# A change to a kernel

A Trainium2 kernel in Tile. Each change is traced through the code before it is run; then its result is given, and at the end why.

## The inputs

From the reference program:

~~~python
D_MODEL = 1024
BATCH = 1
SEQ = 512
DEPTH = 1
CTX_LEN = 256
GRID_W = 64
ROPE_BASE = 10000.0
NORM_EPS = 1e-6
DA_HEADS = 4
DA_QK_DIM = 64
DA_V_DIM = 2 * DA_QK_DIM
DA_WIDTH = DA_HEADS * DA_V_DIM
Q_BLOCK = 128
GLA_HEADS = 4
GLA_K_DIM = 64
GLA_V_DIM = 128
GLA_WIDTH = GLA_HEADS * GLA_V_DIM
GLA_GATE_RANK = 16
GLA_GATE_TAU = 16.0
GLA_CHUNK = 64
MIX_WIDTH = DA_WIDTH + GLA_WIDTH
IN_PROJ_SIZES = (DA_HEADS * 2 * DA_QK_DIM, DA_HEADS * 2 * DA_QK_DIM, DA_WIDTH,
                 GLA_HEADS * GLA_K_DIM, GLA_HEADS * GLA_K_DIM, GLA_WIDTH, GLA_WIDTH,
                 GLA_GATE_RANK, GLA_GATE_RANK)
IN_PROJ_DIM = sum(IN_PROJ_SIZES)
N_GROUPS = 4
EXPERTS_PER_GROUP = 8
N_EXPERTS = N_GROUPS * EXPERTS_PER_GROUP
TOP_K = 2
EXPERT_HIDDEN = 512
DISPATCH_BLOCK = 128
DEPTH_2 = 2
D_FF = 2816
FFN_RES_SCALE = 0.5
A_HEADS = 8
A_HEAD_DIM = 64
A_PATTERNS = ((128, 1), (512, 4), (2048, 16))
A_BLOCK = 128
B_HEADS = 4
B_HEAD_DIM = 128
B_CONV = 4
B_CHUNK = 64
C_GROUPS = 4
def setup_inputs(seed=0):
    out = dict(first_inputs(seed))
    for name, value in second_inputs(seed + 1).items():
        if name != "x":
            out[name + "_2"] = value
    return out
def setup_inputs(seed=0):
    import zlib
    import numpy as np
    out = dict(_drawn_inputs(seed))
    spreads = {}
    factors = {'norm_mix_g': 3.892,
     'da_lambda': 6.947,
     'da_subln_g': 36.155,
     'gla_gate_b': 3.247,
     'gla_norm_g': 8.0,
     'router_group_b': 44.168,
     'router_expert_b': 29.824,
     'odd_conv_b_2': 3.826,
     'odd_d_skip_2': 9.578,
     'norm_ffn_g': 8.0}
    for name, (base, spread) in spreads.items():
        noise = np.random.default_rng([zlib.crc32(name.encode()), seed]).standard_normal(out[name].shape)
        drawn = base * np.exp(spread * noise) if base else spread * noise
        out[name] = jnp.asarray(drawn.astype(out[name].dtype))
    for name, factor in factors.items():
        out[name] = (out[name] * factor).astype(out[name].dtype)
    return out
~~~

## The kernel

This version passes the check below. Parts that the changes do not touch are left out, as marked.

~~~python
from contextlib import ExitStack
import concourse.bass as bass
import concourse.tile as tile
from concourse import mybir
F32 = mybir.dt.float32
F32R = mybir.dt.float32r
I32 = mybir.dt.int32
AF = mybir.ActivationFunctionType
OP = mybir.AluOpType
AX = mybir.AxisListType
PSUM = bass.MemoryType.PSUM
EPS = 1e-6
D = 1024
KD = D // 128
T = 512
NT = T // 128
NCONST = {}
def const_array():
# ... lines 19 to 37 left out
    for k, v in parts.items():
        NCONST[k] = (n, n + v.shape[1])
        n += v.shape[1]
        arrs.append(v.astype(np.float32))
    return np.ascontiguousarray(np.concatenate(arrs, axis=1))
class Env:
    def __init__(self, ctx, tc, cst, wbufs, whbufs, heap):
        self.tc = tc
        self.nc = tc.nc
        self.const = ctx.enter_context(tc.tile_pool(name="const", bufs=1))
        self.dram = ctx.enter_context(tc.tile_pool(name="dram", bufs=1, space=bass.MemoryType.DRAM))
        words = heap * 512 + wbufs * 2048 + whbufs * 1024
        at = (self.nc.sbuf_base + 31) // 32 * 32
        self.nc.alloc_sbuf_tensor("arena", [128, words], F32)
        self.arena = at
# ... lines 53 to 60 left out
        self.free_at = {i: 0 for i in range(heap)}
        self.clock = 0
        self.held = {}
        self.low = heap
        self.zone = 16
        self.tmp = ctx.enter_context(tc.tile_pool(name="tmp", bufs=3))
        self.ps = ctx.enter_context(tc.tile_pool(name="ps", bufs=1, space=PSUM))
        self.banks(mm=range(0, 4), aux=range(4, 8))
        self.cst = self.const.tile([128, cst.shape[1]], F32, name="cst")
# ... lines 70 to 76 left out
    def place(self, name, words, dt, at):
        self.nname += 1
        return self.nc.alloc_sbuf_tensor_at(f"{name}_{self.nname}", [128, words], dt, offset=self.arena + 4 * at).ap()
    def g(self, name, dt=F32, n=1):
        best = None
# ... lines 82 to 88 stand in the diff
        i = best[1]
        for k in range(n):
            del self.free_at[i + k]
        self.low = min(self.low, len(self.free_at))
        ap = self.place(name, n * 512, dt, i * 512)
        self.held[id(ap)] = (ap, i, n, name)
        return ap
    def free(self, *aps):
        self.clock += 1
        for ap in aps:
            _, i, n, _ = self.held.pop(id(ap))
            for k in range(n):
                self.free_at[i + k] = self.clock
    def small(self, shape, name, dt=F32, bufs=2):
        return self.tmp.tile(shape, dt, name=name, bufs=bufs)
# ... lines 104 to 119 left out
    def cols(self, name, rows):
        n = rows.shape[0]
        out = self.const.tile([128, n], F32, name=name)
        for r0 in range(0, n, 128):
            m = min(128, n - r0)
            t = self.tmp.tile([128, 128], F32, tag="colr", name="colr", bufs=2)
            self.nc.sync.dma_start(t[:m], rows[r0:r0 + m])
            p = self.aux()
            self.nc.tensor.transpose(p[:, :m], t[:m, :], self.ident[:m, :m])
            self.nc.vector.tensor_copy(out[:, r0:r0 + m], p[:, :m])
        return out
    def banks(self, **sets):
        self.sets = {k: list(v) for k, v in sets.items()}
    def bank(self, which="mm"):
        s = self.sets[which]
        s.append(s.pop(0))
        return self.ps.tile([128, 512], F32, tag=f"b{s[-1]}", name="bank", bufs=1)
    def aux(self):
        return self.bank("aux")
    def split(self, hi, lo, src):
        self.nc.scalar.copy(hi, src)
# ... lines 141 to 146 stand in the diff
    def less_raw(self):
        self.ring = [o for o in self.ring if o not in self.himore]
    def used_w(self, *views):
        for v in views:
            for i, (w, ap) in enumerate(self.lent):
                if w is v:
                    self.free(ap)
                    del self.lent[i]
                    break
    def load_w(self, src, kt, w):
# ... lines 157 to 159 left out
        else:
            o = self.ring.pop(0)
            self.ring.append(o)
        v, r = (self.place("raw", kt * w, t, o).rearrange("p (k f) -> p k f", k=kt) for t in (F32, F32R))
        if ap is not None:
            self.lent.append((v, ap))
        self.nc.sync.dma_start(v, src.rearrange("(k p) f -> p k f", p=128))
        return v, r
    def load_split(self, src, kt, w, pw=None):
        v, lov = self.load_w(src, kt, w)
        pieces = {}
        pw = pw or min(w, 128 if kt == 8 else 512)
        pk = min(kt, 1024 // pw)
        for c in range(0, w, pw):
            for k in range(0, kt, pk):
                kn = min(pk, kt - k)
                cn = min(pw, w - c)
                self.hiring.append(self.hiring.pop(0))
                h = self.place("whi", kn * cn, F32R, self.hiring[-1]).rearrange("p (k f) -> p k f", k=kn)
                self.nc.scalar.copy(h, v[:, k:k + kn, c:c + cn])
                self.nc.vector.tensor_tensor(lov[:, k:k + kn, c:c + cn], v[:, k:k + kn, c:c + cn], h,
                                             op=OP.subtract)
                pieces[k // pk, c // pw] = h
# ... lines 183 to 188 stand in the diff
        for i, (ah, al, bh, bl) in enumerate(pairs):
            self.nc.tensor.matmul(out, ah, bh, start=i == 0, stop=False)
            self.nc.tensor.matmul(out, ah, bl, start=False, stop=False)
            self.nc.tensor.matmul(out, al, bh, start=False, stop=i == n - 1)
    def rstd(self, out, ssum, n, scale=1.0):
        k = 1.0 / (scale * scale)
        self.nc.scalar.activation(out, ssum, AF.Sqrt, bias=self.eps_col(EPS * k), scale=k / n)
        self.nc.vector.reciprocal(out, out)
    def eps_col(self, v):
        if v not in self._eps:
            t = self.const.tile([128, 1], F32, name=f"eps{len(self._eps)}")
# ... lines 200 to 220 left out
    def transpose(self, out, in_):
        self.nc.tensor.transpose(out, in_, self.ident)
    def norm_rows(self, src, gain=None):
        nc = self.nc
        ss = self.tmp.tile([128, 1], F32, name="n_ss")
        rs = self.tmp.tile([128, 1], F32, name="n_rs")
        xn = self.g("xn", n=2)
        nc.scalar.activation(xn, src, AF.Square, accum_out=ss)
        self.rstd(rs, ss, D)
        if gain is None:
            nc.vector.tensor_scalar(xn, src, rs, None, op0=OP.mult)
        else:
            nc.vector.scalar_tensor_tensor(xn, src, rs, gain, op0=OP.mult, op1=OP.mult)
        return xn
    def new_x(self):
        return self.g("xh", F32R, 8), self.g("xl", F32R, 8)
    def norm_to_T(self, src, t, gain, xh, xl):
        nc = self.nc
        xn = self.norm_rows(src, gain)
        xh, xl = (v.rearrange("p (k t) -> p k t", k=KD) for v in (xh, xl))
        tt = slice(t * 128, (t + 1) * 128)
        for q in range(KD // 4):
            kk = slice(q * 4, q * 4 + 4)
# ... lines 244 to 247 left out
            self.split(xh[:, kk, tt], xl[:, kk, tt], pv)
        self.free(xn)
    def add_norm(self, h, y, gain, scale=1.0):
        nc = self.nc
        ss = self.tmp.tile([128, 2], F32, name="a_ss")
        rs = self.tmp.tile([128, 1], F32, name="a_rs")
# ... lines 254 to 265 left out
GROUPS = ((0, 8), (8, 8), (16, 6))
def halves(first):
    return ((0, 256), (256, 512)) if first else ((0, 512),)
def proj_T(E, w, c0, xh, xl, evac, first=False):
    at = E.load_split(w[:, c0:c0 + 256], KD, 256)
    banks = [E.bank(), E.bank()]
    for a, b in halves(first):
        for m in range(2):
            E.mm3(banks[m][:, a:b], [at(k, m * 128, m * 128 + 128) + (xh[:, k, a:b], xl[:, k, a:b])
                                     for k in range(KD)])
    for m in range(2):
        evac(m, banks[m])
def proj_T1(E, w, c0, xh, xl):
    at = E.load_split(w[:, c0:c0 + 128], KD, 128)
    bank = E.bank()
    E.mm3(bank, [at(k, 0, 128) + (xh[:, k, :], xl[:, k, :]) for k in range(KD)])
    return bank
def proj_tok(E, w, c0, xh, xl, evac):
    at = E.load_split(w[:, c0:c0 + 256], KD, 256, pw=256)
    for i in range(NT // 2):
        bank = E.bank()
# ... lines 287 to 290 left out
def conv4(E, bank, col, bias=0.0):
    nc = E.nc
    cv = E.g("cv")
    nc.scalar.activation(cv, bank, AF.Identity, scale=col(3))
    for s in (1, 2, 3):
        nc.vector.scalar_tensor_tensor(cv[:, s:], bank[:, :T - s], col(3 - s), cv[:, s:], op0=OP.mult, op1=OP.add)
    nc.scalar.activation(cv, cv, AF.Silu, bias=bias)
# ... lines 298 to 302 left out
    nc.scalar.activation(t, t, AF.Exp, scale=-1.0)
    nc.scalar.activation(t, t, AF.Ln, bias=E.eps_col(1.0))
    nc.vector.scalar_tensor_tensor(out, x, 0.0, t, op0=OP.max, op1=OP.add)
def ffn(E, xh_, xl_, wg, wu, wd, y, done):
    nc = E.nc
    xh, xl = (t.rearrange("p (k t) -> p k t", k=KD) for t in (xh_, xl_))
    for gi, (k0, kg) in enumerate(GROUPS):
        acts = []
        for cc in range(kg // 2):
            c0 = (k0 + 2 * cc) * 128
            g = E.load_split(wg[:, c0:c0 + 256], KD, 256)
            u = E.load_split(wu[:, c0:c0 + 256], KD, 256)
            banks = [(E.bank(), E.bank()) for m in range(2)]
# ... lines 316 to 330 left out
        last = gi == len(GROUPS) - 1
        if last:
            E.free(xh_, xl_)
        ch = {}
# ... lines 335 to 361 left out
def blk(t, i):
    return t[:, i * 128:(i + 1) * 128]
def tiles4(t):
    return t.rearrange("p (a b) -> p a b", a=4)
class Even:
    def __init__(self, E, a, xh, xl):
        self.E, self.xh_, self.xl_ = E, xh, xl
        self.xh, self.xl = (t.rearrange("p (k t) -> p k t", k=KD) for t in (xh, xl))
        self.w, self.wout = a["even_w_in"], a["even_w_out"]
        self.a = a
    def scalars(self):
        E, nc, a = self.E, self.E.nc, self.a
# ... lines 374 to 376 left out
        bank = proj_T1(E, self.w, 3592 - 128, self.xh, self.xl)
        raw = E.g("raw")
# ... lines 379 to 390 left out
        nc.vector.tensor_tensor(g, g, alog.unsqueeze(1).to_broadcast(sh), op=OP.mult)
# ... lines 392 to 407 left out
        E, nc = self.E, self.E.nc
# ... lines 409 to 418 left out
        E, nc = self.E, self.E.nc
# ... lines 420 to 429 left out
    def prep(self, h, q, k, v):
        E, nc = self.E, self.E.nc
# ... lines 432 to 435 left out
        sc = E.small([128, 3, NT], "dsc", bufs=2)
# ... lines 437 to 524 left out
        E, nc = self.E, self.E.nc
# ... lines 526 to 528 left out
        S = st3(0, 1)
        nc.gpsimd.memset(S, 0.0)
        o = [E.g("od") for i in range(2)]
        po = None
# ... lines 533 to 568 left out
        E, nc = self.E, self.E.nc
# ... lines 570 to 578 left out
        E, nc = self.E, self.E.nc
# ... lines 580 to 607 left out
        E, nc = self.E, self.E.nc
# ... lines 609 to 619 left out
    def attention(self, j, qa, ka, va):
        E, nc = self.E, self.E.nc
        lnc = E.c("lnc")
        for m in range(2):
            pts = []
            for e in range(2):
                es = slice(e * 64, e * 64 + 64)
                b0, b1, b2 = E.aux(), E.aux(), E.aux()
                where = {0: (b0, 0), 1: (b1, 0), 2: (b2, 0), 3: (b1, 384)}
                for qt in range(NT):
# ... lines 630 to 635 left out
                    mx = E.small([128, 1], "d_mx", bufs=4)
                    nc.vector.tensor_reduce(mx, p, axis=AX.X, op=OP.max, negate=True)
                    den = E.small([128, 1], "d_den", bufs=4)
# ... lines 639 to 652 left out
            for jt in range(NT):
                for e in range(2):
                    c0 = (jt % 2) * 256 + (2 * m + e) * 64
# ... lines 656 to 664 left out
        E = self.E
# ... lines 666 to 684 left out
def out_proj(E, w, o, y, done):
    ch = [E.load_split(w[k * 128:(k + 2) * 128, :], 2, D, pw=512) for k in range(0, 8, 2)]
# ... lines 687 to 701 left out
class Odd:
    def __init__(self, E, a, xh, xl):
        self.E, self.xh_, self.xl_ = E, xh, xl
        self.xh, self.xl = (t.rearrange("p (k t) -> p k t", k=KD) for t in (xh, xl))
        self.a, self.w = a, a["odd_w_in"]
    def scalars(self):
        E, nc, a = self.E, self.E.nc, self.a
# ... lines 709 to 720 left out
        bank = proj_T1(E, self.w, 5152 - 128, self.xh, self.xl)
        raw = E.g("raw")
# ... lines 723 to 732 left out
        nc.scalar.activation(av, av, AF.Exp, scale=-1.0)
        nc.scalar.activation(av, av, AF.Ln, bias=E.eps_col(1.0))
        nc.vector.scalar_tensor_tensor(self.dt, x, 0.0, av, op0=OP.max, op1=OP.add)
        nc.vector.tensor_tensor(av, self.dt, alog.unsqueeze(1).to_broadcast(sh), op=OP.mult)
# ... lines 737 to 756 left out
        bank = proj_T1(self.E, self.w, c0, self.xh, self.xl)
        return conv4(self.E, bank, lambda k: cw[:, k * 24 + i:k * 24 + i + 1], cb[:, i:i + 1])
    def group_BC(self, g):
        E, nc = self.E, self.E.nc
# ... lines 761 to 775 left out
        E, nc = self.E, self.E.nc
# ... lines 777 to 797 left out
    def quad(self, q, BC, x, z, y):
        E, nc = self.E, self.E.nc
# ... lines 800 to 804 left out
        S = None
        sring = E.g("ostate")
        sr = [sring[:, 0:256], sring[:, 256:512]]
        for i in range(2):
# ... lines 809 to 839 left out
            for a in range(2):
# ... lines 841 to 848 left out
                if t < NT - 1:
# ... lines 850 to 859 left out
                    S = Sn
# ... lines 861 to 876 left out
    def group_out(self, g, y, acc, done):
        E, nc = self.E, self.E.nc
        gw = E.g("gw")
        src = self.a["odd_out_norm_w"]
        nc.sync.dma_start(gw, bass.AP(tensor=src.tensor, offset=src.offset + g * 512, ap=[[0, 128], [1, 512]]))
        w = self.a["odd_w_out"]
        ch = [E.load_split(w[g * 512:(g + 1) * 512, c * 512:(c + 1) * 512], 4, 512) for c in range(2)]
        for t in range(NT):
# ... lines 885 to 895 left out
            E.split(oh, ol, p)
            for c in range(2):
                pb = E.bank()
                E.mm3(pb, [(blk(oh, k), blk(ol, k)) + ch[c](k, 0, 512) for k in range(4)])
                if g == 0:
                    acc[t, c] = E.g("y")
                    nc.scalar.copy(acc[t, c], pb)
# ... lines 903 to 909 left out
        E = self.E
# ... lines 911 to 930 left out
L = 256
LC = L // 128
def rope_tables():
# ... lines 934 to 936 left out
    t = np.arange(T)
# ... lines 938 to 941 left out
    return np.ascontiguousarray(np.concatenate([np.cos(ang), np.sin(ang) * sign], axis=1).astype(np.float32))
class Mixer1:
    def __init__(self, E, a):
        self.E, self.a, self.w = E, a, a["w_in"]
    def mod_start(self):
        E, nc, a = self.E, self.E.nc, self.a
        t = E.g("crow")
        nc.sync.dma_start(t[0:8, 0:128], a["c"].rearrange("a (k p) -> (a k) p", p=128))
        nc.sync.dma_start(t[8:16, 0:128], a["c_ctx"].rearrange("(k p) -> k p", p=128))
        p = E.aux()
        nc.tensor.transpose(p[:, 0:16], t[:16, 0:128], E.ident[:16, :16])
        E.free(t)
        self.sT = E.const.tile([128, KD, 32], F32, name="sT")
# ... lines 955 to 960 stand in the diff
        E, nc = self.E, self.E.nc
        bank = E.bank()
        for k in range(KD):
            w, _ = E.load_w(self.a["w_ada"][k * 128:(k + 1) * 128, r * 2048:(r + 1) * 2048], 1, 2048)
            for j in range(4):
                nc.tensor.matmul(bank[32 * j:32 * j + 32, :], self.sT[:, k, :], w[:, 0, j * 512:(j + 1) * 512],
                                 start=k == 0, stop=k == KD - 1)
        m = E.g("modrow")
        nc.scalar.copy(m, bank)
        p = E.aux()
        for b in range(4):
            E.transpose(blk(p, b), blk(m, b))
        for row in range(2):
            src = p.rearrange("p (b j x) -> p j b x", b=4, j=4)[:, :, :, row]
            nc.vector.tensor_tensor(self.mc[:, r * 16:(r + 1) * 16, row].rearrange("p (j b) -> p j b", j=4), src,
                                    self.bada[:, r * 16:(r + 1) * 16].rearrange("p (j b) -> p j b", j=4), op=OP.add)
        return m
    def gate_rows(self, m, r, j0):
        E, nc = self.E, self.E.nc
        gt = E.g("gt", n=2)
        src = self.a["b_ada"]
        nc.sync.dma_start(gt, bass.AP(tensor=src.tensor, offset=src.offset + r * 2048 + j0 * 512,
                                      ap=[[0, 128], [1, 1024]]))
        for i in range(2):
            j = j0 + i
            p = E.aux()
# ... lines 987 to 1023 stand in the diff
                bank = E.bank()
                E.mm3(bank, [at(k, *ms) + (self.xh[:, k, :], self.xl[:, k, :]) for k in range(KD)])
                lat(m, bank)
            if ctx is not None:
                bank = E.bank()
                E.mm3(bank[:, :L], [at(k, *ms) + (self.ch[:, k, :], self.cl[:, k, :]) for k in range(KD)])
                ctx(m, bank[:, :L])
    def proj_tok(self, c0, func, ctx):
        E = self.E
        at = E.load_split(self.w[:, c0:c0 + 256], KD, 256, pw=256)
        for i in range(3 if ctx else 2):
            xh, xl = (self.ch, self.cl) if i == 2 else (self.xh, self.xl)
            bank = E.bank()
            for j in range(2):
                t = j if i == 2 else 2 * i + j
                tt = slice(t * 128, (t + 1) * 128)
                E.mm3(bank[:, j * 256:(j + 1) * 256], [(xh[:, k, tt], xl[:, k, tt]) + at(k, 0, 256)
                                                       for k in range(KD)])
            func(i, bank)
    def copy_to(self, dst, name, func=None):
        E = self.E
        def f(i, bank):
            t = E.g(name)
            if func is None:
                E.nc.scalar.copy(t[:, :bank.shape[1]], bank)
            else:
                E.nc.scalar.activation(t, bank, func)
            dst.append(t)
# ... lines 1052 to 1058 stand in the diff
            nc.sync.dma_start(self.w2[96 + 16 * d:112 + 16 * d, d * 256:(d + 1) * 256], a["gla_gate_w2"][d])
# ... lines 1060 to 1067 stand in the diff
        self.gv = []
        for j in range(2):
            v = []
            self.proj_tok(2048 + j * 256, self.copy_to(v, "gv"), True)
            self.gv.append(v)
        def qevac(m, bank):
            t = E.g("gq")
            nc.scalar.mul(t, bank, 0.125)
            self.ql.append(t)
        self.proj_T(1536, 256, qevac, None)
    def gv_at(self, tile, h):
        i, j = (2, tile) if tile < LC else divmod(tile - LC, 2)
        return self.gv[h // 2][i][:, j * 256 + (h % 2) * 128:j * 256 + (h % 2) * 128 + 128]
    def gla_dir(self, d, o):
        E, nc = self.E, self.E.nc
        NA = LC + NT
        tri = E.c("bup" if d == 0 else "blo")
        gs = []
        for i in range(NA // 2):
            p = E.aux()
            for j in range(2):
                t = 2 * i + j
                nc.tensor.matmul(p[:, j * 256:(j + 1) * 256], self.lr[96:128, t * 128:(t + 1) * 128],
                                 self.w2[96:128, d * 256:(d + 1) * 256], start=True, stop=True)
            x, l = E.g("gx"), E.g("gl")
            nc.vector.tensor_tensor(x.rearrange("p (a f) -> p a f", a=2), p.rearrange("p (a f) -> p a f", a=2),
                                    self.gb[:, d * 256:(d + 1) * 256].unsqueeze(1).to_broadcast([128, 2, 256]), op=OP.add)
            nc.scalar.activation(l, x, AF.Abs)
            nc.scalar.activation(l, l, AF.Exp, scale=-1.0)
            nc.scalar.activation(l, l, AF.Ln, bias=E.eps_col(1.0))
            nc.vector.scalar_tensor_tensor(x, x, 0.0, l, op0=OP.min, op1=OP.subtract)
            E.free(l)
            gs.append(x)
        ebl = E.small([128, 2, 12], "ebl")
        edge = 63 if d == 0 else 0
        for ft in range(2):
            sc = []
            banks = []
            for part, n, t0 in ((0, LC, 0), (1, NT, LC)):
                p = E.aux()
                for t in range(n):
                    tt = t0 + t
                    c0 = (tt % 2) * 256 + ft * 128
                    nc.tensor.matmul(blk(p, t), gs[tt // 2][:, c0:c0 + 128], tri, start=True, stop=True)
                banks.append((p, n * 128, part))
            last = E.small([128, 12], "blast")
            kt = E.g("kend", n=2)
            for p, w, part in banks:
                nch = w // 64
                c0 = 0 if part == 0 else 4
                bv = p[:, :w].rearrange("p (c i) -> p c i", i=64)
                nc.vector.tensor_scalar(last[:, c0:c0 + nch], bv[:, :, edge], 1.0 / 16, None, op0=OP.mult)
                ke = E.g("ke")
                kev = ke[:, :w].rearrange("p (c i) -> p c i", i=64)
                nc.vector.scalar_tensor_tensor(kev, bv, -1.0 / 16, last[:, c0:c0 + nch].unsqueeze(2).to_broadcast(
                    [128, nch, 64]), op0=OP.mult, op1=OP.add)
                nc.scalar.activation(ke[:, :w], ke[:, :w], AF.Exp)
                src = self.kc[:, ft * L:(ft + 1) * L] if part == 0 else self.kl[ft]
                nc.gpsimd.tensor_tensor(ke[:, :w], ke[:, :w], src, op=OP.mult)
# ... lines 1127 to 1129 left out
                o0 = 0 if part == 0 else L
                nc.scalar.copy(kt[:, o0:o0 + w], pt[:, :w])
                E.free(ke)
                if part == 1:
# ... lines 1134 to 1139 left out
                    for e in range(2):
                        es = slice(e * 64, e * 64 + 64)
                        ps = E.aux()
# ... lines 1143 to 1153 left out
    def gla_states(self, d, ft, kt, ebl, qd, sc, o):
        E, nc = self.E, self.E.nc
# ... lines 1156 to 1158 left out
        S = blk(gst, 3)
        nc.gpsimd.memset(S, 0.0)
        for i in range(0, 11, 4):
            ps = (E.aux(), E.aux())
            steps = range(i, min(i + 4, 11))
            for i2 in steps:
                c = order[i2]
                t, r = c // 2, (c % 2) * 64
                rs = slice(r, r + 64)
                for e in range(2):
                    es = slice(e * 64, e * 64 + 64)
                    nc.tensor.matmul(blk(ps[c % 2], (i2 - i) // 2)[es, :], kt[rs, t * 128 + e * 64:t * 128 + e * 64 + 64],
                                     self.gv_at(t, 2 * ft + e)[rs, :], start=True, stop=True)
            for i2 in steps:
# ... lines 1173 to 1179 left out
                S = Sn
        E.free(kt, gst)
        for e in range(2):
            es = slice(e * 64, e * 64 + 64)
            p = E.aux()
            for t in range(NT):
                nc.tensor.matmul(blk(p, t), blk(sc[e], t), self.gv_at(LC + t, 2 * ft + e), start=True, stop=False)
                for r in range(2):
                    rs = slice(r * 64, r * 64 + 64)
# ... lines 1189 to 1197 left out
        E.free(qd, hs, *sc)
    def gla_finish(self, o):
        E, nc, a = self.E, self.E.nc, self.a
        gr = []
        for j in range(2):
            z = []
            self.proj_tok(2560 + j * 256, self.copy_to(z, "gr", AF.Silu), False)
            gr.append(z)
        gcol = self.gcols[:, 1:2]
        oh = []
        for h in range(4):
            ss = E.small([128, 4], "g_ss")
            sq = E.g("sq")
            nc.gpsimd.tensor_tensor(sq, o[h], o[h], op=OP.mult)
            nc.vector.tensor_reduce(ss, tiles4(sq), axis=AX.X, op=OP.add)
            E.free(sq)
            E.rstd(ss, ss, 128)
            nc.vector.tensor_tensor(tiles4(o[h]), tiles4(o[h]), ss.unsqueeze(2).to_broadcast([128, 4, 128]), op=OP.mult)
# ... lines 1216 to 1223 left out
            oh.append(self.scaled_split(p, gcol, "goh"))
# ... lines 1225 to 1227 left out
    def scaled_split(self, p, gcol, name):
        E, nc = self.E, self.E.nc
        hi, lo = E.g(name, F32R), E.g(name, F32R)
        nc.scalar.mul(hi, p, gcol)
        nc.vector.scalar_tensor_tensor(lo, p, gcol, hi.bitcast(F32), op0=OP.mult, op1=OP.subtract)
        return hi, lo
    def lam_setup(self):
        E, nc, a = self.E, self.E.nc, self.a
        t = E.g("lam")
        src = a["da_lambda"]
        nc.sync.dma_start(t[:, 0:256], bass.AP(tensor=src.tensor, offset=src.offset, ap=[[0, 128], [1, 256]]))
# ... lines 1239 to 1241 left out
        s = E.const.tile([128, 4], F32, name="lams")
        nc.vector.tensor_reduce(s[:, 0:2], pr, axis=AX.X, op=OP.add)
        nc.scalar.activation(s[:, 0:2], s[:, 0:2], AF.Exp)
        nc.vector.tensor_tensor(s[:, 2:3], s[:, 1:2], s[:, 0:1], op=OP.subtract)
        nc.vector.tensor_scalar(s[:, 3:4], s[:, 2:3], -0.2, None, op0=OP.add)
        self.nlam = s[:, 3:4]
# ... lines 1248 to 1252 left out
        nc.tensor.transpose(p[:, 0:2], g[:2, 0:128], E.ident[:2, :2])
        E.free(g)
        self.gcols = E.const.tile([128, 2], F32, name="gcols")
        nc.vector.tensor_scalar(self.gcols[:, 0:1], p[:, 0:1], 0.8, None, op0=OP.mult)
        nc.vector.tensor_copy(self.gcols[:, 1:2], p[:, 1:2])
# ... lines 1258 to 1341 stand in the diff
        nc.vector.tensor_tensor(ss, ss, r0s, op=OP.mult)
# ... lines 1343 to 1349 stand in the diff
        return self.scaled_split(p, self.gcols[:, 0:1], "doh")
# ... lines 1351 to 1360 stand in the diff
        self.gla_dir(1, o)
        E.free(self.lr, self.w2, self.gb, *self.kl, self.kc, *self.ql)
        for v in self.gv:
            E.free(*v)
        self.da_kv()
        goh = self.gla_finish(o)
        m = self.mod_round(1)
        gt = self.gate_rows(m, 1, 0)
        E.free(m)
        self.da_q()
        E.free(self.xh_, self.xl_)
# ... lines 1372 to 1381 stand in the diff
        for t in range(NT):
            tt = slice(t * 128, (t + 1) * 128)
            h = E.g("h", n=2)
            nc.sync.dma_start(h, a["x"][0][tt, :])
            ops = [(hi[:, tt], lo[:, tt]) for hi, lo in doh + goh]
            for c in range(2):
                cs = slice(c * 512, c * 512 + 512)
                p = E.bank()
                E.mm3(p, [ops[k] + ch[k // 2](k % 2, c * 512, c * 512 + 512) for k in range(8)])
# ... lines 1391 to 1394 left out
            x1.append(h)
        for u in doh + goh:
# ... lines 1397 to 1401 left out
class Moe:
    ONCE = 4
    def __init__(self, E, a, mc, gate):
        self.E, self.a, self.mc, self.gate = E, a, mc, gate
    def bcast_rows(self, name, cols):
        E, nc = self.E, self.E.nc
        p = E.aux()
        for t in range(NT):
            nc.tensor.matmul(blk(p, t), cols[:, t:t + 1].to_broadcast([128, 128]), E.ident, start=True, stop=True)
        r = E.g(name)
        nc.scalar.copy(r, p)
        return r
    def first_hot(self, out, x, mx, n, iota, tag):
        E, nc = self.E, self.E.nc
        sh = [128, NT, n]
        v = self.cut(sh)
        mn = self.cut([128, NT])
        nc.vector.tensor_tensor(v, x, mx.unsqueeze(2).to_broadcast(sh), op=OP.is_equal)
        nc.vector.tensor_tensor(v, v, iota.unsqueeze(1).to_broadcast(sh), op=OP.mult)
        nc.vector.tensor_reduce(mn, v, axis=AX.X, op=OP.min)
        nc.vector.tensor_tensor(out, v, mn.unsqueeze(2).to_broadcast(sh), op=OP.is_equal)
    def prepare(self, h):
        E, nc, a = self.E, self.E.nc, self.a
        E.zone = 24
        E.more_raw(self.ONCE)
        gn = E.cols("gffn", a["norm_ffn_g"].rearrange("a (k p) -> (a k) p", p=128))
        self.A = E.const.tile([128, KD], F32, name="ffA")
        nc.vector.tensor_scalar(self.A, self.mc[:, 32:40, 0], 1.0, None, op0=OP.add)
        nc.vector.tensor_tensor(self.A, self.A, gn, op=OP.mult)
        self.B = self.mc[:, 24:32, 0]
        wr = E.g("wr")
        wrv = wr[:, 0:36 * KD].rearrange("p (k n) -> p k n", k=KD)
# ... lines 1434 to 1436 left out
        for src, c0, n in ((a["router_group_b"], 0, 4), (a["router_expert_b"], 4, 32)):
            nc.sync.dma_start(br[:, c0:c0 + n], bass.AP(tensor=src.tensor, offset=src.offset, ap=[[0, 128], [1, n]]))
        self.xh, self.xl = [], []
# ... lines 1440 to 1442 left out
        for t in range(NT):
# ... lines 1444 to 1449 left out
            for q in range(2):
# ... lines 1451 to 1454 left out
                for j in range(4):
                    k = 4 * q + j
                    nc.scalar.activation(hT[:, k * 128:(k + 1) * 128], blk(p, j), AF.Identity,
                                         scale=self.A[:, k:k + 1], bias=self.B[:, k:k + 1])
# ... lines 1459 to 1467 left out
    def route(self, lg):
        E, nc = self.E, self.E.nc
# ... lines 1470 to 1474 left out
        nc.vector.tensor_reduce(gm, glog, axis=AX.X, op=OP.max)
        ge = sm("ge", 4)
        nc.vector.tensor_tensor(ge, glog, gm.unsqueeze(2).to_broadcast([128, NT, 4]), op=OP.subtract)
        nc.scalar.activation(ge, ge, AF.Exp)
        nc.vector.tensor_reduce(gs, ge, axis=AX.X, op=OP.add)
# ... lines 1480 to 1483 left out
        nc.vector.tensor_tensor(sel, elog, og.unsqueeze(3).to_broadcast([128, NT, 4, 8]), op=OP.mult)
        es = sm("es", 8)
        nc.vector.tensor_reduce(es, sel.rearrange("p t g e -> p t e g"), axis=AX.X, op=OP.add)
        m1, m2 = sm("m1"), sm("m2")
        nc.vector.tensor_reduce(m1, es, axis=AX.X, op=OP.max)
# ... lines 1489 to 1491 left out
        nc.vector.tensor_reduce(m2, es, axis=AX.X, op=OP.max)
# ... lines 1493 to 1531 left out
        self.before = self.cut([128, 32])
# ... lines 1533 to 1537 left out
        for i in range(2):
            r, e, b = sm(f"r{i}"), sm(f"e{i}"), sm(f"b{i}")
            for dst, row in ((r, None), (e, io32), (b, self.before)):
                src = rank if row is None else row.unsqueeze(1).to_broadcast(sh)
# ... lines 1542 to 1558 left out
    def gather(self, slots, offset, width):
        E, nc = self.E, self.E.nc
# ... lines 1561 to 1563 left out
        for t, oh in enumerate(ohs):
            f = E.g("hotf")
            sc = E.small([128, 2], "hsc", bufs=4)
# ... lines 1567 to 1576 left out
        for k in range(KD):
# ... lines 1578 to 1582 left out
            nc.scalar.activation(xv[:, k, :width], p[:, :width], AF.Identity, scale=self.A[:, k:k + 1],
                                 bias=self.B[:, k:k + 1])
        E.free(hots)
        return xe, xv
    def scatter_hot(self, srow, col):
        E, nc = self.E, self.E.nc
        j, c = E.g("cj"), E.g("comb", F32R)
        ws = E.small([128, 2], "ws", bufs=4)
        for i in range(2):
            nc.vector.scalar_tensor_tensor(j, srow[i], col, self.wrow[i], op0=OP.is_equal, op1=OP.mult,
                                           accum_out=ws[:, i:i + 1])
# ... lines 1594 to 1598 left out
    def pair(self, e0, xv, s0):
        E, nc, a = self.E, self.E.nc, self.a
        half = lambda e: slice(e * 64, e * 64 + 64)
        pg, pu = E.bank(), E.bank()
        for nm, bank in (("expert_w_gate", pg), ("expert_w_up", pu)):
# ... lines 1604 to 1621 left out
        po = [E.bank(), E.bank()]
# ... lines 1623 to 1634 left out
        E, nc = self.E, self.E.nc
# ... lines 1636 to 1645 left out
        E, nc = self.E, self.E.nc
# ... lines 1647 to 1656 left out
    def overflow(self, h):
        E, nc, a = self.E, self.E.nc, self.a
# ... lines 1659 to 1668 left out
        with self.E.tc.For_i(0, n, 1):
# ... lines 1670 to 1694 left out
            po = [E.bank(), E.bank()]
# ... lines 1696 to 1720 left out
        E, nc = self.E, self.E.nc
# ... lines 1722 to 1754 left out
        E = Env(ctx, tc, a["cst"], 5, 8, HEAP)
# ... lines 1756 to 1772 left out
        def sub(run, gi, scale, nxt, before=None):
# ... lines 1774 to 1816 left out
~~~

## The check

Each version is built for the chip and then run in the instruction-level simulator with its race detector on. The run must end, and the outputs must be finite and agree with the reference within bounds. A version can fail by a data race, a semaphore race, a deadlock, NaN or inf, wrong values, a read of memory that it has not written, or a refusal by the build. The simulator fills memory that was never written with NaN and refuses most reads of bytes that still belong to an earlier tile. Tile gives a tile its slot at its first write; tiles of one tag take their slots in the order in which the code first writes them, while other ready work may be reordered; a deadlock over slots is found when the kernel is built. The race detector takes semaphore waits and drains, with what follows from them, as order. Queue order serves between TensorE's matmuls and transposes, except in the row-tile case below; on another engine it does not order a compute instruction's write after an earlier compute instruction's read, whatever the distance. It also counts as data races, when nothing orders them, two engines on one PSUM bank and 32-partition quadrant, reads included; two matmuls from different row tiles of one tiling mode into one bank and quadrant; and two Pool instructions in which different Q7 cores both read or both write the same 16 partitions, the cores being counted from each operand's start partition. A wait on an engine's compute instruction covers its earlier compute instructions. Most reads of SBUF or PSUM bytes last written under another tensor's name are refused, padding included.

## Change 1, to the kernel above

~~~diff
--- before.py
+++ after.py
@@ -82,7 +82,9 @@
         for i in range(self.nslot - n + 1):
             if all(i + k in self.free_at for k in range(n)):
                 zone = (i < self.zone) != (n >= 4)
-                age = (zone, i % min(n, 4) > 0, max(self.free_at[i + k] for k in range(n)))
+                last = max(self.free_at[i + k] for k in range(n))
+                tear = i % min(n, 4) > 0 or n == 1 and i ^ 1 in self.free_at
+                age = (zone, last > self.clock - 8, tear, last)
                 if best is None or age < best[0]:
                     best = (age, i)
         assert best is not None, (name, [(v[1], v[3]) for v in self.held.values()])
@@ -141,6 +143,8 @@
         self.nc.vector.tensor_tensor(lo, src, hi, op=OP.subtract)
     def more_raw(self, n):
         self.ring = self.himore + self.ring
+        self.lend(n)
+    def lend(self, n):
         for i in range(n):
             ap = self.g("once", n=4)
             self.once.append((self.held[id(ap)][1] * 512, ap))
@@ -183,6 +187,7 @@
         def at(k, c0, c1):
             c = c0 // pw
             return pieces[k // pk, c][:, k % pk, c0 - c * pw:c1 - c * pw], lov[:, k, c0:c1]
+        at.raw = v
         return at
     def mm3(self, out, pairs):
         n = len(pairs)
@@ -955,6 +960,7 @@
         nc.gpsimd.memset(self.sT, 0.0)
         nc.scalar.activation(self.sT[:, :, 0:2], p[:, 0:16].rearrange("p (a k) -> p k a", a=2), AF.Silu)
         self.bada = E.cols("bada", a["b_ada"].rearrange("a (i p) -> (a i) p", p=128))
+        self.gmix = E.cols("gmix", a["norm_mix_g"].rearrange("a (k p) -> (a k) p", p=128))
         self.mc = E.const.tile([128, 48, 2], F32, name="mc")
         self.rows = {}
     def mod_round(self, r):
@@ -987,37 +993,45 @@
             nc.tensor.matmul(p, E.c("sel0")[32 * j:32 * j + 32, :], m[32 * j:32 * j + 32, :], start=True, stop=True)
             nc.vector.tensor_tensor(gt[:, i * 512:(i + 1) * 512], gt[:, i * 512:(i + 1) * 512], p, op=OP.add)
         return gt
-    def inputs(self):
+    def inputs_start(self):
         E, nc, a = self.E, self.E.nc, self.a
         self.xh_, self.xl_ = E.new_x()
         self.xh, self.xl = (t.rearrange("p (k t) -> p k t", k=KD) for t in (self.xh_, self.xl_))
         self.ch_, self.cl_ = E.g("ch", F32R, 4), E.g("cl", F32R, 4)
         self.ch, self.cl = (t.rearrange("p (k t) -> p k t", k=KD) for t in (self.ch_, self.cl_))
-        gn = E.cols("gmix", a["norm_mix_g"].rearrange("a (k p) -> (a k) p", p=128))
-        sc = E.const.tile([128, KD, 2], F32, name="msc")
-        nc.vector.tensor_scalar(sc, self.mc[:, 8:16, :], 1.0, None, op0=OP.add)
-        nc.vector.tensor_tensor(sc, sc, gn.unsqueeze(2).to_broadcast([128, KD, 2]), op=OP.mult)
-        for row, src, n, xh, xl in ((1, a["ctx"][0], LC, self.ch, self.cl), (0, a["x"][0], NT, self.xh, self.xl)):
+        self.raw = []
+        for src, n in ((a["ctx"][0], LC), (a["x"][0], NT)):
             xn = []
             for t in range(n):
                 s = E.g("xin", n=2)
                 nc.sync.dma_start(s, src[t * 128:(t + 1) * 128, :])
                 xn.append(E.norm_rows(s))
                 E.free(s)
+            w = n * 128
+            raw = E.g("xraw", n=KD * n // 4)
+            self.raw.append(raw)
             for k in range(KD):
                 p = E.aux()
                 for t in range(n):
                     E.transpose(blk(p, t), xn[t][:, k * 128:(k + 1) * 128])
-                f = E.g("xf")
-                w = n * 128
-                nc.scalar.activation(f[:, :w], p[:, :w], AF.Identity, scale=sc[:, k, row:row + 1],
-                                     bias=self.mc[:, k, row:row + 1])
-                E.split(xh[:, k, :], xl[:, k, :], f[:, :w])
-                E.free(f)
+                (nc.vector.tensor_copy if k % 2 else nc.scalar.copy)(raw[:, k * w:(k + 1) * w], p[:, :w])
             E.free(*xn)
-    def proj_T(self, c0, ncol, lat, ctx):
+    def inputs_mod(self):
+        E, nc = self.E, self.E.nc
+        sc = E.const.tile([128, KD, 2], F32, name="msc")
+        nc.vector.tensor_scalar(sc, self.mc[:, 8:16, :], 1.0, None, op0=OP.add)
+        nc.vector.tensor_tensor(sc, sc, self.gmix.unsqueeze(2).to_broadcast([128, KD, 2]), op=OP.mult)
+        for k in range(KD):
+            for row, raw, n, xh, xl in ((0, self.raw[1], NT, self.xh, self.xl), (1, self.raw[0], LC, self.ch, self.cl)):
+                f = raw[:, k * n * 128:(k + 1) * n * 128]
+                scale, bias = sc[:, k, row:row + 1], self.mc[:, k, row:row + 1]
+                nc.scalar.activation(xh[:, k, :], f, AF.Identity, scale=scale, bias=bias)
+                nc.vector.tensor_scalar(f, f, scale, bias, op0=OP.mult, op1=OP.add)
+                nc.vector.tensor_tensor(xl[:, k, :], f, xh[:, k, :].bitcast(F32), op=OP.subtract)
+        E.free(*self.raw)
+    def proj_T(self, c0, ncol, lat, ctx, at=None):
         E = self.E
-        at = E.load_split(self.w[:, c0:c0 + ncol], KD, ncol)
+        at = at or E.load_split(self.w[:, c0:c0 + ncol], KD, ncol)
         for m in range(ncol // 128):
             ms = (m * 128, m * 128 + 128)
             if lat is not None:
@@ -1052,7 +1066,6 @@
         return f
     def gla_proj(self):
         E, nc, a = self.E, self.E.nc, self.a
-        self.lr = E.g("lr", n=2)
         self.w2 = E.g("w2")
         nc.gpsimd.memset(self.w2[96:128, :], 0.0)
         for d in range(2):
@@ -1060,8 +1073,10 @@
         self.gb = E.g("gateb")
         src = a["gla_gate_b"]
         nc.sync.dma_start(self.gb, bass.AP(tensor=src.tensor, offset=src.offset, ap=[[0, 128], [1, 512]]))
+        self.lr = E.g("lr", n=2)
         self.proj_T(3104 - 128, 128, lambda m, b: nc.scalar.copy(self.lr[:, L:L + T], b),
-                    lambda m, b: nc.scalar.copy(self.lr[:, 0:L], b))
+                    lambda m, b: nc.scalar.copy(self.lr[:, 0:L], b), self.wlr)
+        E.used_w(self.wlr.raw)
         self.kl, self.kc, self.ql = [], E.g("gkc"), []
         self.proj_T(1792, 256, self.copy_to(self.kl, "gk"),
                     lambda m, b: nc.scalar.copy(self.kc[:, m * L:(m + 1) * L], b))
@@ -1258,84 +1273,102 @@
     def rope(self, dst):
         E, nc = self.E, self.E.nc
         def f(m, bank):
-            x, y = E.g("rx"), E.g("ry")
+            x, y = dst(m), E.g("ry")
             nc.vector.stream_shuffle(y, bank, [i ^ 16 for i in range(32)])
             nc.vector.tensor_tensor(x, bank, self.cs[:, 0:T], op=OP.mult)
             nc.gpsimd.tensor_tensor(y, y, self.cs[:, T:2 * T], op=OP.mult)
             nc.gpsimd.tensor_tensor(x, x, y, op=OP.add)
             E.free(y)
-            dst.append(x)
         return f
     def da_kv(self):
         E, nc = self.E, self.E.nc
         self.cs = E.g("cs", n=2)
         nc.sync.dma_start(self.cs, self.a["rope"])
-        self.dk, self.dkc, self.dv = [], [], []
+        self.dk, self.dv = [], []
         for j in range(2):
-            kc = E.g("dkc")
-            self.dkc.append(kc)
-            self.proj_T(512 + j * 256, 256, self.rope(self.dk), lambda m, b: nc.scalar.copy(kc[:, m * L:(m + 1) * L], b))
+            kk = E.g("dk", n=3)
+            self.dk.append(kk)
+            self.proj_T(512 + j * 256, 256, self.rope(lambda m: kk[:, m * (T + L):m * (T + L) + T]),
+                        lambda m, b: nc.scalar.copy(kk[:, m * (T + L) + T:(m + 1) * (T + L)], b))
         for j in range(2):
             v = []
             self.proj_tok(1024 + j * 256, self.copy_to(v, "dv"), True)
             self.dv.append(v)
         E.free(self.ch_, self.cl_)
     def da_q(self):
-        self.dq = []
+        self.dq = [self.E.g("dq") for h in range(4)]
         for j in range(2):
-            self.proj_T(j * 256, 256, self.rope(self.dq), None)
+            self.proj_T(j * 256, 256, self.rope(lambda m: self.dq[2 * j + m]), None)
         self.E.free(self.cs)
     def dv_at(self, tile, h):
         i, j = (2, tile) if tile < LC else divmod(tile - LC, 2)
         return self.dv[h // 2][i][:, j * 256 + (h % 2) * 128:j * 256 + (h % 2) * 128 + 128]
+    def da_start(self):
+        E, nc = self.E, self.E.nc
+        zero = E.g("zero")
+        nc.gpsimd.memset(zero, 0.0)
+        self.qm = [[[E.g("qm", F32R) for part in range(2)] for m in range(2)] for s in range(2)]
+        for s in self.qm:
+            for m in range(2):
+                for u in s[m]:
+                    o = slice(64 - m * 64, 128 - m * 64)
+                    nc.gpsimd.tensor_copy(u[o, :], zero[o, :])
+        E.free(zero)
     def da_head(self, h):
         E, nc = self.E, self.E.nc
-        po = E.bank()
-        r0s = E.small([128, NT], "r0s")
-        kc = self.dkc[h // 2][:, (h % 2) * L:(h % 2 + 1) * L]
+        n = T + L
+        qm = self.qm[h % 2]
+        for m in range(2):
+            es = slice(m * 64, m * 64 + 64)
+            nc.scalar.copy(qm[m][0][es, :], self.dq[h][es, :])
+            nc.vector.tensor_tensor(qm[m][1][es, :], self.dq[h][es, :], qm[m][0][es, :].bitcast(F32), op=OP.subtract)
+        kr = self.dk[h // 2][:, (h % 2) * n:(h % 2 + 1) * n]
+        kk = E.g("khl", F32R, 3)
+        kh, kl = kk[:, 0:n], kk[:, n:2 * n]
+        nc.scalar.copy(kh, kr)
+        nc.gpsimd.tensor_tensor(kl, kr, kh.bitcast(F32), op=OP.subtract)
+        o = E.g("do")
+        rs = E.small([128, NT, 2], "da_rs")
         for qt in range(NT):
-            ps, dens = [], []
+            lat, ctx = (E.bank("S"), E.bank("S")), E.bank("S")
             for m in range(2):
-                es = slice(m * 64, m * 64 + 64)
-                b0, b1 = E.aux(), E.aux()
-                q = blk(self.dq[h], qt)[es, :]
-                nc.tensor.matmul(b0[:, :L], q, kc[es, :], start=True, stop=True)
-                nc.tensor.matmul(b1, q, self.dk[h][es, :], start=True, stop=True)
-                mx = E.small([128, 2], "a_mx", bufs=4)
-                nc.vector.tensor_reduce(mx[:, 0:1], b0[:, :L], axis=AX.X, op=OP.max)
-                nc.vector.tensor_reduce(mx[:, 1:2], b1, axis=AX.X, op=OP.max)
-                mn = E.small([128, 1], "a_mn", bufs=4)
-                nc.vector.tensor_scalar(mn, mx[:, 0:1], mx[:, 1:2], -0.125, op0=OP.max, op1=OP.mult)
-                p = E.g("p", n=2)
-                den = E.small([128, 2], "a_den", bufs=4)
-                nc.scalar.activation(p[:, :L], b0[:, :L], AF.Exp, bias=mn, scale=0.125, accum_out=den[:, 0:1])
-                nc.scalar.activation(p[:, L:L + T], b1, AF.Exp, bias=mn, scale=0.125, accum_out=den[:, 1:2])
-                nc.vector.tensor_tensor(den[:, 0:1], den[:, 0:1], den[:, 1:2], op=OP.add)
-                ps.append(p)
-                dens.append(den)
+                qh, ql = (blk(u, qt) for u in qm[m])
+                E.mm3(lat[m], [(qh, ql, kh[:, 0:T], kl[:, 0:T])])
+                E.mm3(ctx[:, m * L:(m + 1) * L], [(qh, ql, kh[:, T:n], kl[:, T:n])])
+            mx = E.small([128, 4], "a_mx", bufs=4)
+            for m in range(2):
+                nc.vector.tensor_reduce(mx[:, m:m + 1], lat[m], axis=AX.X, op=OP.max)
+            nc.vector.tensor_reduce(mx[:, 2:4], ctx.rearrange("p (m l) -> p m l", m=2), axis=AX.X, op=OP.max)
+            nc.vector.tensor_tensor(mx[:, 0:2], mx[:, 0:2], mx[:, 2:4], op=OP.max)
+            nc.vector.tensor_scalar(mx[:, 0:2], mx[:, 0:2], -0.125, None, op0=OP.mult)
+            p = E.g("p", n=3)
+            den = E.small([128, 4], "a_den", bufs=4)
+            for m in range(2):
+                for i, src in ((0, lat[m]), (1, ctx[:, m * L:(m + 1) * L])):
+                    nc.scalar.activation(p[:, m * n + i * T:m * n + (T, n)[i]], src, AF.Exp, bias=mx[:, m:m + 1],
+                                         scale=0.125, accum_out=den[:, 2 * i + m:2 * i + m + 1])
+            nc.vector.tensor_tensor(den[:, 0:2], den[:, 0:2], den[:, 2:4], op=OP.add)
+            nc.vector.reciprocal(rs[:, qt, :], den[:, 0:2])
             f = E.small([128, 1], "a_f", bufs=4)
-            nc.vector.reciprocal(f, dens[1][:, 0:1])
-            nc.vector.tensor_scalar(f, f, dens[0][:, 0:1], self.nlam, op0=OP.mult, op1=OP.mult)
-            nc.vector.reciprocal(r0s[:, qt:qt + 1], dens[0][:, 0:1])
-            n = L + T
-            nc.vector.scalar_tensor_tensor(ps[0][:, :n], ps[1][:, :n], f, ps[0][:, :n], op0=OP.mult, op1=OP.add)
-            E.free(ps[1])
-            t0, t1 = E.aux(), E.aux()
-            for t in range(LC + NT):
-                dst = blk(t0, t) if t < 4 else blk(t1, t - 4)
-                E.transpose(dst, blk(ps[0], t))
-            E.free(ps[0])
+            nc.vector.tensor_scalar(f, rs[:, qt, 1:2], den[:, 0:1], self.nlam, op0=OP.mult, op1=OP.mult)
+            nc.vector.scalar_tensor_tensor(p[:, 0:n], p[:, n:2 * n], f, p[:, 0:n], op0=OP.mult, op1=OP.add)
+            t0, t1 = E.bank("T"), E.bank("T")
+            for t in range(6):
+                E.transpose(blk(t0, t) if t < 4 else blk(t1, t - 4), blk(p, t))
+            E.free(p)
             at = E.g("at", n=2)
             nc.scalar.copy(at[:, 0:512], t0)
-            nc.vector.tensor_copy(at[:, 512:768], t1[:, 0:256])
-            for t in range(LC + NT):
-                nc.tensor.matmul(blk(po, qt), blk(at, t), self.dv_at(t, h), start=t == 0, stop=t == LC + NT - 1)
+            nc.scalar.copy(at[:, 512:768], t1[:, 0:256])
+            po = blk(t1, 2)
+            for t in range(6):
+                nc.tensor.matmul(po, blk(at, t), self.dv_at((t + LC) % 6, h), start=t == 0, stop=t == 5)
             E.free(at)
-        o = E.g("do")
-        nc.vector.tensor_copy(o, po)
+            nc.vector.tensor_copy(blk(o, qt), po)
+        E.free(kk)
         sq = E.g("sq")
         nc.gpsimd.tensor_tensor(sq, o, o, op=OP.mult)
         ss = E.small([128, NT], "d_ss")
+        r0s = rs[:, :, 0]
         nc.vector.tensor_reduce(ss, tiles4(sq), axis=AX.X, op=OP.add)
         E.free(sq)
         nc.vector.tensor_tensor(ss, ss, r0s, op=OP.mult)
@@ -1343,7 +1376,7 @@
         E.rstd(ss, ss, 128)
         nc.vector.tensor_tensor(ss, ss, r0s, op=OP.mult)
         nc.vector.tensor_tensor(tiles4(o), tiles4(o), ss.unsqueeze(2).to_broadcast([128, 4, 128]), op=OP.mult)
-        p = E.aux()
+        p = E.bank("T")
         for t in range(NT):
             E.transpose(blk(p, t), blk(o, t))
         E.free(o)
@@ -1351,10 +1384,13 @@
     def run(self):
         E, nc, a = self.E, self.E.nc, self.a
         self.mod_start()
-        m = self.mod_round(0)
-        E.free(m)
+        self.inputs_start()
+        E.lend(1)
+        self.wlr = E.load_split(self.w[:, 3104 - 128:3104], KD, 128)
+        E.free(self.mod_round(0))
+        self.inputs_mod()
         self.lam_setup()
-        self.inputs()
+        E.banks(mm=range(0, 3), aux=range(3, 8))
         self.gla_proj()
         o = []
         self.gla_dir(0, o)
@@ -1372,10 +1408,16 @@
         m = self.mod_round(2)
         self.gt2 = self.gate_rows(m, 2, 2)
         E.free(m)
-        doh = [self.da_head(h) for h in range(4)]
-        E.free(*self.dk, *self.dkc, *self.dq)
-        for v in self.dv:
-            E.free(*v)
+        E.banks(S=range(0, 6), T=range(6, 8))
+        self.da_start()
+        doh = []
+        for h in range(4):
+            doh.append(self.da_head(h))
+            E.free(self.dq[h])
+            if h % 2:
+                E.free(self.dk[h // 2], *self.dv[h // 2])
+        E.free(*[u for s in self.qm for m in s for u in m])
+        E.banks(mm=range(0, 4), aux=range(4, 8))
         w = a["w_out"]
         ch = [E.load_split(w[k * 128:(k + 2) * 128, :], 2, D, pw=512) for k in range(0, 8, 2)]
         x1 = []
~~~

### Trace

**Step 1. The diff in order.**
- `Env.g`: the slot key becomes `(zone, last > clock - 8, tear, last)`.
- `more_raw` is divided and `lend(n)` takes four-slot heap pieces into `self.once`.
- `load_split`: `at.raw = v`.
- `mod_start`: `self.gmix` is built by `cols`.
- `inputs` becomes `inputs_start` (norm, transpose into `xraw`) and `inputs_mod` (scale, shift, split into `xh/xl/ch/cl`).
- `proj_T` takes an optional `at`.
- `gla_proj`: `lr` is allocated later and uses `self.wlr`, then `used_w`.
- `rope` writes into a given destination. `dk` is a three-slot tensor, latent then context for each head; `dkc` is gone. `dq` is allocated in advance.
- `da_start` makes eight F32R `qm` slots with a zeroed half.
- `da_head`: three-term matmuls over 128 rows, PSUM sets S (0-5) and T (6,7), output in `blk(t1, 2)`.
- `run`: new order, `E.banks` switched three times, progressive frees.

**Step 2. Can the new slot choice leave no run of eight for `xraw`?** `crow` takes slot 16 and frees it at clock 1. `xh` is 0-7 and `xl` 8-15. `ch` compares slot 16 (last 1) with 20 (last 0) and takes 20-23; `cl` takes 24-27. Context trips: `xin` 18, `xn` 28, `xin` 30, `xn` 32; `xraw` takes 36-39. After `E.free(*xn)`, x trips: `xin` 34, `xn` 40, then pairs 42/44, 46/48, 50/52 if the heap reaches that far. All of 28-35 is then free, so eight slots starting at the aligned 28 exist. `lend(1)` needs four: 16-19 are free. HEAP is not printed, so later totals cannot be compared with a limit.

**Step 3. Is da_head heavier than the gla phase?** At h=1: `goh` 8, `doh` 2, `dq` 3, `dk` 6, `dv` 6, `qm` 8, `khl` 3, `do` 1, `p` 3, gates 4: 44. In `gla_dir`, `xh/xl/ch/cl` hold 24, `gv` 6, `kl/kc/ql` 5, `lr/w2/gb` 4, `gs` 3, `o` up to 4, `kend` 2, plus `ke`, `qd`, `sc`: about 50. The new phase is below that older peak. Fragmentation for n=3 cannot be settled.

**Step 4. Does the early weight survive?** `wlr` has kt=8, w=128: 1024 words inside the lent 2048. Its high part is one piece in `hiring`. `mod_round(0)` calls `load_w` only, which does not rotate `hiring`, and neither `inputs_mod` nor `lam_setup` splits weights. The next `load_split` comes after the `lr` projection in `gla_proj`. `E.used_w(self.wlr.raw)` compares `w is v` with the same object; the pop from `once` is in left-out lines. The `lr` region is written in columns 0:256 and 256:768 before `gla_dir` reads 128 columns for each of six tiles.

**Step 5. inputs_mod values.** `raw` for x is 8*512 words, eight slots; for ctx 8*256, four slots; every column is written by the k loop. ScalarE writes `xh` from `f`, then VectorE overwrites `f` in place. That write after ScalarE's read is a cross-engine dependence on one named tensor, which Tile tracks. VectorE then subtracts the rounded `xh`. Row 0 pairs with `raw[1]` (x) and row 1 with `raw[0]` (ctx), as before. `self.mc` rows 0:16 come from `mod_round(0)`, which precedes.

**Step 6. dk layout.** m=0: rope 0:512, context 512:768. m=1: 768:1280 and 1280:1536, the end of three slots. `da_head` reads `(h%2)*768` onward. The lambdas close over `kk` and `j`, but are called inside the same iteration, so late binding does not bite.

**Step 7. Does the padded contraction read unwritten bytes?** For m=0 the zeroed half is 64:128 and the written half 0:64; for m=1 the reverse. The copies for h=2,3 rewrite only `es`, so the zeros persist. Both halves carry the same tensor name. Products are q times its own half plus zero times finite k. No row tiles arise, since all 128 rows are used.

**Step 8. PSUM groups.** `lat[0]`, `lat[1]`, `ctx` take three of S each qt. The two groups in `ctx` run one after the other; the second `start` clears bits only, and the Trainium skill's PSUM page says data stays. The first is closed, so its sum survives. Transposes 4,5 fill `t1` columns 0:256. `po` is 256:384. Could the first output matmul, needing only `at` 0:128, write `t1` while ScalarE still reads `t1[:, 0:256]`? Same bank, two engines; both are accesses to one tile, and Tile serializes same-bank pairs of two engines within a tensor. Closed.

**Step 9. Bank rotation.** Each qt takes 6 and 7; the closing `E.bank("T")` takes 6, so the next head starts at 7. Every earlier holder's last use is coded before the next tile of its tag. No call in `da_head` asks for `mm` or `aux`, and the sets are restored before `E.bank()` in the output loop. With `mm` at three, the printed gla projections hold one bank at a time.

**Step 10. Softmax arithmetic.** Maxima: columns 0,1 latent, 2,3 context, merged, times -0.125. `p` for m, i: m*768+0..512 and m*768+512..768. `den[:, 2*i+m]`, folded into 0:2. `f = (1/den1)*den0*nlam`; `p0 + f*p1`, later scaled by `rs[:, :, 0]`. Values: `(t+2)%6` gives 2,3,4,5,0,1, hence latent 0-3 then context 0,1, matching the new order. Correct.

**Step 11. New Pool instructions.** `gpsimd.tensor_copy(u[o, :], zero[o, :])` with o=64:128 has core 0 on partitions 64-79, while a full-height Pool operation has core 4 there. The zero memset is read by the copies, so Tile puts a wait between. Afterwards the s=1, m=0 copies and the h=0 `kl` subtraction touch different bytes. `kl` waits on ScalarE's `kh`, which in the code follows ScalarE's own `qm` copies for s=0 only, and those write the other halves than the Pool copies. If the detector's Pool rule applies regardless of bytes, and Tile adds nothing, this pair is open. The printed lines do not show whether Tile orders such pairs; on shared bytes the later readers in PE carry waits. The suspicion remains as the main risk, unproved.

**Step 12. Operand rules.** No Pool operand is in PSUM. Pool writes F32R from F32, and the Trainium skill does not say that this is refused. `tensor_scalar` gets two F32 pointer scalars, and each matmul output is at most one bank.

**Step 13. Weighing.** Values, layout, banks and lifetimes close. The riskiest accesses are the half-height Pool copies beside full-height Pool work (Step 11). The closest PSUM one is `po` in `t1`, closed by Tile's same-bank ordering. The heap limit is unseen, but the new phase is below an older peak. The forecast is a pass, with a Pool race as the chief alternative.

Verdict before the run: it passes the check (chance of passing: 66 in 100).

### Result

The version passed the check.

## Why change 1 passed

A near version read memory that it had not written, or went out of bounds:

~~~text
RuntimeError: Attempt to read data for sbuf tensor raw_21_232 (id: 47) accessed memory that's potentially conflicting with
  - raw_31_266 (line 79, 
~~~

From that version to this one:

~~~diff
--- before.py
+++ after.py
@@ -83,5 +83,7 @@
             if all(i + k in self.free_at for k in range(n)):
                 zone = (i < self.zone) != (n >= 4)
-                age = (zone, i % min(n, 4) > 0, max(self.free_at[i + k] for k in range(n)))
+                last = max(self.free_at[i + k] for k in range(n))
+                tear = i % min(n, 4) > 0 or n == 1 and i ^ 1 in self.free_at
+                age = (zone, last > self.clock - 8, tear, last)
                 if best is None or age < best[0]:
                     best = (age, i)
@@ -142,4 +144,6 @@
     def more_raw(self, n):
         self.ring = self.himore + self.ring
+        self.lend(n)
+    def lend(self, n):
         for i in range(n):
             ap = self.g("once", n=4)
@@ -184,4 +188,5 @@
             c = c0 // pw
             return pieces[k // pk, c][:, k % pk, c0 - c * pw:c1 - c * pw], lov[:, k, c0:c1]
+        at.raw = v
         return at
     def mm3(self, out, pairs):
@@ -1072,4 +1077,5 @@
         self.proj_T(3104 - 128, 128, lambda m, b: nc.scalar.copy(self.lr[:, L:L + T], b),
                     lambda m, b: nc.scalar.copy(self.lr[:, 0:L], b), self.wlr)
+        E.used_w(self.wlr.raw)
         self.kl, self.kc, self.ql = [], E.g("gkc"), []
         self.proj_T(1792, 256, self.copy_to(self.kl, "gk"),
@@ -1380,4 +1386,5 @@
         self.mod_start()
         self.inputs_start()
+        E.lend(1)
         self.wlr = E.load_split(self.w[:, 3104 - 128:3104], KD, 128)
         E.free(self.mod_round(0))
~~~

The place most easily broken is the weight loaded early. `self.wlr` is filled before `E.free(self.mod_round(0))`, but its low part `lov` is first read by the matmuls in `gla_proj`. In between, `mod_round(0)` calls `load_w` eight times (KD = 8).

`Env(ctx, tc, a["cst"], 5, 8, HEAP)` gives five raw buffers, and `self.ring.pop(0)` with `self.ring.append(o)` reuses them in turn. In the near version the fifth of those eight loads therefore lands on the early weight.

The names agree. Counting the printed `place` calls, the early weight gets `raw_20` (F32) and `raw_21` (F32R, the low part), then `whi_22`. The fifth `w_ada` load starts at `raw_31`. The message refuses a read of `raw_21` in conflict with `raw_31`.

`E.lend(1)` removes this. It holds a four-slot heap piece of 2048 words and puts it in `self.once`. The branch of `load_w` that takes it is left out, but `self.lent.append((v, ap))` shows that such a load is lent memory. `g` cannot give the piece away until `E.used_w(self.wlr.raw)`, coded after the projection, finds it through `at.raw = v`. The rule, that most reads of bytes last written under another tensor's name are refused, comes from the check and the message.

The trace in hindsight. The forecast was right. Step 4 decided it, but only in part: it put the raw weight "inside the lent 2048" and showed that `hiring` is not rotated. It never counted the eight `load_w` calls against the five-buffer ring, which is the danger that lending removes. It rested on the left-out lines of `load_w` for the pop from `once`.

The sum of 44 in step 3 recounts.

The pass settles for this build that the heap has room, which steps 2 and 3 could not compare with a limit. It also settles that the build accepts the F32R Pool writes of step 12, and that the detector reports no race for the half-height Pool copies of step 11. It does not show what orders those copies, and on a chip that is not run.

To carry over. When a load into a rotating buffer is moved ahead of other loads, count the loads between it and its last read against the ring's size. If they reach it, check that the buffer is held outside the ring until that read is coded.
